# A change to a kernel

A Trainium2 kernel in Tile. Each change is traced through the code before it is run; then its result is given, and at the end why.

## The inputs

From the reference program:

~~~python
D_MODEL = 1024
BATCH = 1
SEQ = 1024
DEPTH = 1
DEC_BATCH = 8
DEC_SEQ = 8
PAST_LEN = 8192
PAGE_SIZE = 128
D_INNER = D_MODEL
HEAD_DIM = 64
N_HEADS = D_INNER // HEAD_DIM
N_GROUPS = 2
HEADS_PER_GROUP = N_HEADS // N_GROUPS
D_STATE = 128
CONV_WIDTH = 4
CONV_DIM = D_INNER + 2 * N_GROUPS * D_STATE
SSD_CHUNK = 128
D_POOL = D_MODEL // 2
POOL_WINDOWS = (2, 4, 8, 16)
N_POOL_GROUPS = len(POOL_WINDOWS)
POOL_GROUP = D_POOL // N_POOL_GROUPS
POOL_HIST = max(POOL_WINDOWS) - 1
N_BRANCHES = 2
EPS = 1e-6
IN_SPLITS = (D_INNER, CONV_DIM, N_HEADS, D_POOL, D_POOL, N_BRANCHES * D_MODEL)
D_IN_PROJ = sum(IN_SPLITS)
IN_OFFSETS = tuple(int(v) for v in np.cumsum(IN_SPLITS)[:-1])
kernel_name = 'hybrid_ssd_pool_gated_decoder_step'
F32 = jnp.float32
_first_inputs = setup_inputs
_narrow_inputs = setup_inputs
~~~

The reference program's inputs, by name, type and shape:

~~~text
x_prompt: float32 [1, 1024, 1024]
x_sample: float32 [8, 8, 1024]
state_conv: float32 [1, 8, 3, 1536]
state_ssm: float32 [1, 8, 16, 64, 128]
state_pool: float32 [1, 8, 15, 512]
norm_pre: float32 [1, 1024]
w_in: float32 [1, 1024, 5648]
conv_w: float32 [1, 4, 1536]
conv_b: float32 [1, 1536]
dt_bias: float32 [1, 16]
a_log: float32 [1, 16]
d_skip: float32 [1, 16]
ssm_norm: float32 [1, 1024]
w_branch_a: float32 [1, 1024, 1024]
pool_mix: float32 [1, 4, 128, 128]
pool_scale: float32 [1, 512]
w_branch_b: float32 [1, 512, 1024]
w_out: float32 [1, 1024, 1024]
norm_post: float32 [1, 1024]
~~~

## The kernel

This version passes the check below. Parts that the changes do not touch are left out, as marked.

~~~python
from collections import defaultdict
from contextlib import ExitStack
import concourse.bass as bass
import concourse.tile as tile
from concourse import mybir
from concourse._compat import with_exitstack
from concourse.masks import make_identity
F32 = mybir.dt.float32
F32R = mybir.dt.float32r
I32 = mybir.dt.int32
AF = mybir.ActivationFunctionType
ALU = mybir.AluOpType
D_MODEL = 1024
KD = 8
LP = 1024
DB, DS = 8, 8
NS = DB * DS
LT = LP + NS
CHUNKS = ((0, 256), (256, 640), (640, LT))
CTILES = ((0, 1), (2, 3, 4), (5, 6, 7, 8))
EPS = 1e-6
C_Z, C_X, C_B, C_C, C_DT, C_U, C_G, C_GA, C_GB = 0, 1024, 2048, 2304, 2560, 2576, 3088, 3600, 4624
WINDOWS = (2, 4, 8, 16)
HIST = 15
# ... lines 25 to 36 left out
):
# ... lines 38 to 45 left out
    px = ctx.enter_context(tc.tile_pool(name="px", bufs=2, space=bass.MemoryType.PSUM))
# ... lines 47 to 52 left out
    def zt(shape=(128, LT), dt=F32):
        for s in big:
            if s.free:
                s.free -= 1
                t = s.pool.tile(list(shape), dt, tag=s.tag, name=nm(s.tag))
                owner[id(t)] = (s, t)
                return t
        raise AssertionError("no slot is free")
    def zfree(*ts):
        for t in ts:
            owner.pop(id(t))[0].free += 1
    def rt(n=384):
        return rp.tile([128, 512], F32, tag="r", name=nm("r"))[:, 0:n]
    def mt(shape, dt=F32):
        return sm.tile(shape, dt, tag="m", name=nm("m"))
    def ct(shape, name, dt=F32):
        return cst.tile(shape, dt, name=name)
    def bank(tag):
        return px.tile([128, 512], F32, tag=tag, name=nm(tag))
    def tiny(shape):
        return sm.tile(shape, F32, tag="t", name=nm("t"))
# ... lines 74 to 76 left out
    def bc(ap, n):
        return ap.unsqueeze(len(ap.shape)).to_broadcast(list(ap.shape) + [n])
    main, pe, post = [], defaultdict(list), defaultdict(list)
    def at(slot, fn, *args, key=1):
        post[slot].append((key, len(post[slot]), fn, args))
    def at_pe(slot, fn, *args):
        pe[slot].append((fn, args))
    mtags = ["m0"]
    def psum_main():
        t = mtags.pop(0)
        mtags.append(t)
        return bank(t)
    class Slab:
        def __init__(self, src, col, kn):
            self.src, self.col, self.kn = src, col, kn
        def dma(self):
# ... lines 93 to 103 left out
    def group3(slab, c, rhs):
        a, b = CHUNKS[c]
        box = {}
        def emit():
            ps = box["ps"] = psum_main()
            for k in range(slab.kn):
                for p in range(3):
                    nc.tensor.matmul(ps[:, 0:b - a], slab.w(k, p), rhs(k, p)[:, a:b], start=k == 0 and p == 0,
                                     stop=k == slab.kn - 1 and p == 2)
        main.append(emit)
        t = len(main) - 1
        if all(s is not slab for _, s in slabs):
            slabs.append((t, slab))
        return t, box
    ident = ct([128, 128], "ident")
    make_identity(nc, ident)
# ... lines 120 to 134 left out
    def stl(shape, tag, bufs):
        return cur["s"].tile(shape, F32, tag=tag, bufs=bufs, name=nm(tag))
    half = ct([128, 9], "half")
    nc.gpsimd.memset(half, -0.5)
    def rsqrt(dst, ssq, n, scale):
        nc.gpsimd.tensor_scalar(dst, ssq, scale, EPS, op0=ALU.mult, op1=ALU.add)
        nc.gpsimd.tensor_tensor(dst, dst, half[0:n, 0:dst.shape[1]], op=ALU.pow)
    npre = zt((128, D_MODEL))
    xts = []
    def load_x(t):
        n = 128 if t < 8 else NS
        xt = zt((128, D_MODEL))
        nc.sync.dma_start(xt[0:n], rows[t])
        xts.append(xt)
    def head_norm(t):
        n = 128 if t < 8 else NS
        xt = xts[t]
        sq = tiny([128, 1])
        rs = tiny([128, 1])
        xn = s1.tile([128, D_MODEL], F32, tag="xn", bufs=4, name=nm("xn"))
        nc.scalar.activation(xn[0:n], xt[0:n], AF.Square, accum_out=sq[0:n])
        rsqrt(rs[0:n], sq[0:n], n, 1.0 / D_MODEL)
        if t not in (3, 5, 7):
            nc.vector.scalar_tensor_tensor(xn[0:n], xt[0:n], rs[0:n], npre[0:n], op0=ALU.mult, op1=ALU.mult)
        else:
            nc.gpsimd.tensor_scalar(xn[0:n], xt[0:n], rs[0:n], None, op0=ALU.mult)
            nc.gpsimd.tensor_tensor(xn[0:n], xn[0:n], npre[0:n], op=ALU.mult)
        zfree(xt)
        return xn
    def head_T(t, xn):
        n = 128 if t < 8 else NS
        for hf in range(2):
            ps = bank("xb")
            for k in range(4):
                kk = 4 * hf + k
                nc.tensor.transpose(ps[:, k * 128:k * 128 + n], xn[0:n, kk * 128:kk * 128 + 128], ident[0:n, 0:n])
            src = ps.rearrange("p (k n) -> p k n", k=4)[:, :, 0:n]
            sl = slice(128 * t, 128 * t + n)
# ... lines 173 to 181 left out
    ba = mt([128, 2, 16])
# ... lines 183 to 189 left out
    def consts():
# ... lines 191 to 200 left out
        nc.gpsimd.tensor_tensor(i2, ident[0:32, 0:16], ident[0:32, 16:32], op=ALU.add)
    pbox = {}
    def params_dma():
        prow = pbox["p"] = mt([72, 128])
# ... lines 205 to 216 left out
        nc.sync.dma_start(bias_b, dt_bias[0].partition_broadcast(128))
        nc.sync.dma_start(na, a_log[0].partition_broadcast(128))
    def params_T():
        ps = bank("pst")
        nc.tensor.transpose(ps[:, 0:72], pbox["p"], ident[0:72, 0:72])
        nc.vector.tensor_scalar(par[:, 0:60], ps[:, 0:60], 0.5, None, op0=ALU.mult)
        nc.vector.tensor_copy(par[:, 60:72], ps[:, 60:72])
    def hist_T():
        for hf in range(2):
            ps = bank("pst")
            for i in range(6):
                nc.tensor.transpose(ps[:, 24 * i:24 * i + 24], pbox["h", hf][:, 128 * i:128 * i + 128], ident[0:24, 0:24])
            nc.vector.tensor_copy(histc[hf], ps[:, 0:144].rearrange("p (i k) -> p i k", i=6))
        nc.scalar.activation(na, na, AF.Exp)
        nc.vector.tensor_scalar(na, na, -1.0, None, op0=ALU.mult)
    X, Bt, Ct = [None] * 8, [None] * 2, [None] * 2
    class Conv:
        def __init__(self, i):
            self.i, self.slab = i, Slab(w_in[0], C_X + 128 * i, 8)
            self.R, self.A = {}, {}
        def alloc(self):
            o = self.o = zt()
            i = self.i
            if i < 8:
                X[i] = o
            elif i < 10:
                Bt[i - 8] = o
            else:
# ... lines 245 to 254 stand in the diff
            w = n if c < 2 else n + 88
            ps = box["ps"]
            if c == 0:
                self.alloc()
            R = self.R[c] = rt(3 + w)
# ... lines 260 to 266 stand in the diff
                Rs = R[:, 3 + n:].rearrange("p (b q) -> p b q", q=11)
                nc.gpsimd.tensor_copy(Rs[:, :, 0:3], histc[i // 6][:, i % 6].rearrange("p (b k) -> p b k", b=8))
                nc.scalar.copy(Rs[:, :, 3:11], ps[:, n:n + NS].rearrange("p (b t) -> p b t", b=8))
                nc.gpsimd.tensor_copy(coll[:, i, 0:3], R[:, n:n + 3])
# ... lines 271 to 276 stand in the diff
            a, b = CHUNKS[c]
            n = min(b, LP) - a
            A = self.A[c]
            T = rt(A.shape[1])
            nc.scalar.activation(T, A, AF.Tanh)
            nc.vector.scalar_tensor_tensor(self.o[:, a:a + n], T[:, 0:n], 1.0, A[:, 0:n], op0=ALU.add, op1=ALU.mult)
            if c == 2:
                v = lambda t: bass.AP(t.tensor, t[:, n + 3:n + 4].offset, [list(t.ap[0]), [11, 8], [1, 8]])
                nc.vector.scalar_tensor_tensor(self.o[:, LP:LT].rearrange("p (b t) -> p b t", b=8), v(T), 1.0, v(A),
                                               op0=ALU.add, op1=ALU.mult)
    dtv = ct([128, 9, 16], "dtv")
    acm = ct([128, 9, 16], "acm")
    dte = ct([128, 9, 16], "dte")
    cdec = ct([128, 9, 16], "cdec")
    dscr = dp.tile([2, 16, LT], F32, name="dscr")
    class DtStep:
        def load(self):
            self.raw = mt([128, 8, 16])
            nc.sync.dma_start(self.raw, w_in[0].rearrange("(k p) e -> p k e", p=128)[:, :, C_DT:C_DT + 16])
        def conv(self):
            self.st = s1.tile([128, 8, 128], F32R, tag="dst", name="dst")
            nc.gpsimd.memset(self.st.bitcast(F32), 0.0)
            split(self.st[:, :, 0:16], self.st[:, :, 16:32], self.raw)
        def group(self, c):
            a, b = CHUNKS[c]
            box = {}
            def emit():
                ps = box["ps"] = psum_main()
# ... lines 305 to 310 left out
            at(t + 1, self.evac, c, box)
            if c == 2:
                at_pe(t + 2, self.tok)
                at(t + 2, self.softplus)
                at_pe(t + 4, self.cums)
                at(t + 4, self.cums_post)
                at_pe(t + 5, self.rowsT)
# ... lines 318 to 320 left out
        def evac(self, c, box):
            a, b = CHUNKS[c]
            if c == 0:
                self.dtr = zt((32, LT))
            nc.scalar.copy(self.dtr[:, a:b], box["ps"][0:32, 0:b - a])
        def tok(self):
            pd = self.pd = bank("pst")
# ... lines 328 to 331 left out
            zfree(self.dtr)
        def softplus(self):
            self.tmp = zt((128, 5, 9, 16))
# ... lines 335 to 347 left out
            nc.vector.scalar_tensor_tensor(dtv, v, 0.0, e, op0=ALU.max, op1=ALU.add)
            nc.vector.tensor_tensor(v, dtv, na.unsqueeze(1).to_broadcast([128, 9, 16]), op=ALU.mult)
        def cums(self):
            ps = self.pc = bank("pst")
# ... lines 352 to 355 left out
        def cums_post(self):
            ps = self.pc
            flat = lambda a: a.rearrange("p t h -> p (t h)")
            nc.vector.tensor_copy(flat(acm), ps[:, 0:144])
            nc.scalar.activation(flat(cdec), ps[:, 144:288], AF.Exp)
            nc.vector.tensor_tensor(flat(dte), ps[:, 144:288], flat(acm), op=ALU.subtract)
            nc.scalar.activation(dte, dte, AF.Exp)
        def rowsT(self):
            self.pr = [bank("pst"), bank("pst"), bank("pyo")]
            for c in range(8):
                nc.tensor.matmul(self.pr[c // 4][0:16, 128 * (c % 4):128 * (c % 4) + 128], self.adt[:, c], tri, start=True, stop=True)
            nc.tensor.matmul(self.pr[2][0:16, 0:NS], self.adt[0:64, 8], btri[0:64, 0:64], start=True, stop=True)
            zfree(self.tmp)
        def rows_post(self):
            self.act, self.eat = zt((16, LT)), zt((16, LT))
            for i, p in enumerate(self.pr):
                n = 512 if i < 2 else NS
                sl = slice(512 * i, 512 * i + n)
                nc.vector.tensor_copy(self.act[:, sl], p[0:16, 0:n])
                nc.scalar.activation(self.eat[:, sl], p[0:16, 0:n], AF.Exp)
        def store(self):
            nc.sync.dma_start(dscr[0], self.act)
            nc.sync.dma_start(dscr[1], self.eat)
            zfree(self.act, self.eat)
    BCs = {}
    class Unit:
        def __init__(self, c, u):
            self.c, self.u, self.g = c, u, u // 2
# ... lines 384 to 404 stand in the diff
            B, C = Bt[self.g][:, cols], Ct[self.g][:, cols]
            nc.tensor.transpose(p[:, 256:384], B, ident)
            nc.tensor.matmul(p[:, 384:512], B, C, start=True, stop=True)
        def bc_post(self, c):
            p = self.pb
            BC = BCs[c, self.g] = mt([128, 2, 128])
# ... lines 411 to 417 stand in the diff
                self.E = stl([128, 2, 128], "se", 4)
                for q in range(2):
                    src = dscr[1, self.hd, self.cols].rearrange("(i q) l -> q i l", q=2)[q]
                    nc.sync.dma_start(self.E[64 * q:64 * q + 64], src.partition_broadcast(64))
        def xT(self):
            p = self.px = bank("xb")
            for i in range(2):
                nc.tensor.transpose(p[:, 128 * i:128 * i + 128], X[2 * self.u + i][:, self.cols], ident)
# ... lines 426 to 437 stand in the diff
                hh = 4 * self.u + h
                nc.scalar.activation(A[:, h], A[:, h], AF.Relu, bias=acm[:, self.c, hh:hh + 1], scale=-1.0)
            nc.scalar.activation(A, A, AF.Exp, scale=-1.0)
        def mask(self):
            A = self.A
            nc.vector.tensor_tensor(A, A, BCs[self.c, self.g][:, 1].unsqueeze(1).to_broadcast([128, 4, 128]), op=ALU.mult)
        def mats(self):
            py = self.py = bank("pyo")
            XX, A = self.XX, self.A
            hs = hst[:, self.u]
            for i in range(2):
                for q in range(2):
                    nc.tensor.matmul(py[64 * q:64 * q + 64, 128 * i:128 * i + 128], XX[:, 0, 2 * i + q], A[:, 2 * i + q], start=True, stop=True)
            if self.c:
                for i in range(2):
                    nc.tensor.matmul(py[:, 256 + 128 * i:384 + 128 * i], hs[:, 128 * i:128 * i + 128], Ct[self.g][:, self.cols], start=True, stop=True)
            self.ps = bank("pst")
            nc.tensor.matmul(self.ps[:, 0:256], BCs[self.c, self.g][:, 0], XX[:, 1].rearrange("p h q -> p (h q)"), start=True, stop=True)
        def state(self):
            hs = hst[:, self.u]
            if self.c == 0:
                nc.vector.tensor_copy(hs, self.ps[:, 0:256])
            else:
                hv = hs.rearrange("p (h q) -> p h q", h=4)
                nc.gpsimd.tensor_tensor(hv, hv, bc(cdec[:, self.c, self.hd], 64), op=ALU.mult)
                nc.vector.tensor_tensor(hs, hs, self.ps[:, 0:256], op=ALU.add)
        def out(self):
# ... lines 465 to 469 left out
            for i in range(2):
                j = 2 * self.u + i
                xv = X[j][:, self.cols]
                nc.vector.scalar_tensor_tensor(xv, xv, dsk[:, j:j + 1], self.E[:, i] if self.c else py[:, 128 * i:128 * i + 128],
                                               op0=ALU.mult, op1=ALU.add)
        def endT(self):
            p = self.pe = bank("pst")
            for i in range(2):
                nc.tensor.transpose(p[:, 128 * i:128 * i + 128], hst[:, self.u, 128 * i:128 * i + 128], ident)
        def end(self):
            so = mt([128, 2, 128])
# ... lines 481 to 484 left out
    SC = slice(LP, LT)
    smp = {}
    zs = ct([128, 8, NS], "zs")
    def common_a():
        for q in range(2):
            src = dscr[1, :, SC].rearrange("(i q) l -> q i l", q=2)[q]
            nc.sync.dma_start(es[64 * q:64 * q + 64], src.partition_broadcast(64))
        M = smp["M"] = zt((64, 16, NS))
        nc.sync.dma_start(M, dscr[0, :, SC].partition_broadcast(64))
    def common_b():
        M = smp["M"]
        nc.vector.tensor_tensor(M, M, bc(acm[0:64, 8], NS), op=ALU.subtract)
        nc.vector.tensor_scalar(M, M, 0.0, None, op0=ALU.min)
        nc.scalar.activation(M, M, AF.Exp)
    def common_pe(g):
        p = smp["p"] = bank("pst")
        nc.tensor.transpose(p[0:64, 0:128], Bt[g][:, SC], ident)
        nc.tensor.matmul(p[0:64, 128:192], Bt[g][:, SC], Ct[g][:, SC], start=True, stop=True)
    def common_post(g):
        p, M = smp["p"], smp["M"]
        bst = smp["B", g] = ct([64, 128], f"bst{g}")
        nc.scalar.copy(bst, p[0:64, 0:128])
        cs = smp["C", g] = ct([128, NS], f"cs{g}")
        nc.scalar.copy(cs, Ct[g][:, SC])
        cm = mt([64, 64])
        nc.vector.tensor_tensor(cm, p[0:64, 128:192], btri[0:64, 0:64], op=ALU.mult)
        mg_ = M[:, 8 * g:8 * g + 8]
        nc.vector.tensor_tensor(mg_, mg_, cm.unsqueeze(1).to_broadcast([64, 8, NS]), op=ALU.mult)
    class Pair:
# ... lines 514 to 530 stand in the diff
        def T(self):
# ... lines 532 to 552 stand in the diff
            for b in range(8):
                nc.tensor.matmul(py[:, 64 + 8 * b:72 + 8 * b], self.hT[:, b], cs[:, 8 * b:8 * b + 8], start=True, stop=True)
            self.pn = [bank("pyo"), bank("pst")]
            for hf in range(2):
                nc.tensor.matmul(self.pn[hf], xs[:, 1].rearrange("p h q -> p (h q)"),
                                 self.K[:, 4 * hf:4 * hf + 4].rearrange("p b n -> p (b n)"), start=True, stop=True)
        def out(self):
            j, py = self.j, self.py
            tm = mt([128, NS])
            xv = X[j][:, SC]
            nc.vector.tensor_tensor(tm, py[:, 64:128], es[:, j], op=ALU.mult)
            nc.vector.tensor_tensor(tm, py[:, 0:64], tm, op=ALU.add)
            nc.vector.scalar_tensor_tensor(xv, xv, dsk[:, j:j + 1], tm, op0=ALU.mult, op1=ALU.add)
            for hf in range(2):
                hv = self.h0[:, 4 * hf:4 * hf + 4].rearrange("p b n -> p (b n)")
                nc.vector.tensor_tensor(hv, hv, self.pn[hf], op=ALU.add)
        def store(self):
            j = self.j
            nc.sync.dma_start(ssm_s[0, :, 2 * j:2 * j + 2].rearrange("b h p n -> (h p) b n"), self.h0)
    class ZTile:
        def __init__(self, j):
            self.j, self.slab = j, Slab(w_in[0], C_Z + 128 * j, 8)
        def group(self, c):
            t, box = group3(self.slab, c, hrhs)
            at(t + 1, self.gate, c, box, key=2)
            return t
        def gate(self, c, box):
            a, b = CHUNKS[c]
            n = min(b, LP) - a
            ps = box["ps"]
            T = rt(b - a)
            nc.scalar.activation(T, ps[:, 0:b - a], AF.Tanh, scale=0.5)
            nc.vector.scalar_tensor_tensor(T[:, 0:n], T[:, 0:n], 1.0, ps[:, 0:n], op0=ALU.add, op1=ALU.mult)
            xv = X[self.j][:, a:a + n]
            nc.vector.scalar_tensor_tensor(xv, xv, 0.5, T[:, 0:n], op0=ALU.mult, op1=ALU.mult)
            if c == 2:
                nc.vector.scalar_tensor_tensor(zs[:, self.j], T[:, n:n + NS], 1.0, ps[:, n:n + NS], op0=ALU.add, op1=ALU.mult)
    yhl = {}
    class Norm:
        def __init__(self, g):
            self.g = g
        def place(self, sq, rs, sc):
# ... lines 595 to 600 stand in the diff
                for i in range(4):
                    at(sc[c][i * len(sc[c]) // 4], self.scale, c, i, key=3)
        def squares(self, c):
            a, b = CHUNKS[c]
            s = self.s = rt(b - a)
            nc.scalar.activation(s, X[4 * self.g][:, a:b], AF.Square)
            for i in range(1, 4):
                q = rt(b - a)
                nc.scalar.activation(q, X[4 * self.g + i][:, a:b], AF.Square)
# ... lines 610 to 625 stand in the diff
            for i, t in enumerate(CTILES[c]):
                n = 128 if t < 8 else NS
                nc.tensor.matmul(p[:, 128 * i:128 * i + n], self.rs[0:n, t:t + 1].to_broadcast([n, 128]), ident[0:n, 0:n], start=True, stop=True)
        def scale(self, c, i):
            a, b = CHUNKS[c]
            j = 4 * self.g + i
            if c == 0:
                yhl[j] = (zt(dt=F32R), zt(dt=F32R))
            v = rt(b - a)
            nc.vector.scalar_tensor_tensor(v, X[j][:, a:b], sn(j), self.pb[:, 0:b - a], op0=ALU.mult, op1=ALU.mult)
            split(yhl[j][0][:, a:b], yhl[j][1][:, a:b], v)
            if c == 2:
                zfree(X[j])
    mg = [None] * 8
    def yrhs(k0):
        return lambda k, p: yhl[k0 + k][1 if p == 1 else 0]
    def branch_a0(m):
        slab = Slab(w_branch_a[0, 0:512], 128 * m, 4)
        def fin(c, box):
            a, b = CHUNKS[c]
            if c == 0:
                mg[m] = zt()
            nc.vector.tensor_copy(mg[m][:, a:b], box["ps"][:, 0:b - a])
        for c in range(3):
            t, box = group3(slab, c, yrhs(0))
            at(t + 1, fin, c, box, key=2)
    sgs = {}
    def gate_a(m):
# ... lines 654 to 660 stand in the diff
            at(t + 1, fin, c, box, key=2)
        return t
    def branch_a1(m):
        slab = Slab(w_branch_a[0, 512:1024], 128 * m, 4)
        def fin(c, box):
            a, b = CHUNKS[c]
# ... lines 667 to 672 stand in the diff
        return t
    inv = ct([128, 4, 16], "inv")
    pool = {}
    def pool_setup():
        pr = pool["r"] = zt((120, 512))
        nc.sync.dma_start(pr, state_pool[0].rearrange("b k c -> (b k) c"))
        pi = mt([128, 16], I32)
        pf = mt([128, 16])
        nc.gpsimd.iota(pi, [[1, 16]], base=1, channel_multiplier=0)
        nc.gpsimd.tensor_copy(pf, pi)
        for k, w in enumerate(WINDOWS):
            nc.vector.tensor_scalar(inv[:, k], pf, float(w), None, op0=ALU.min)
        nc.vector.reciprocal(inv, inv)
    def pool_T():
        p = bank("pst")
        for k in range(4):
            nc.tensor.transpose(p[:, 120 * k:120 * k + 120], pool["r"][:, 128 * k:128 * k + 128], ident[0:120, 0:120])
        for k in range(0, 4, 2):
            h = sm.tile([128, 2, 120], F32, tag="hist", bufs=2, name=nm("histp"))
            nc.vector.tensor_copy(h, p[:, 120 * k:120 * k + 240].rearrange("p (k n) -> p k n", k=2))
            pool["h", k], pool["h", k + 1] = h[:, 0], h[:, 1]
        zfree(pool["r"])
    yb = {}
    class Pool:
        def __init__(self, k):
            self.k, self.w = k, WINDOWS[k]
            self.us, self.gs = Slab(w_in[0], C_U + 128 * k, 8), Slab(w_in[0], C_G + 128 * k, 8)
            self.sg = None
        def u_groups(self):
            for c in range(3):
                t, box = group3(self.us, c, hrhs)
                if c == 0:
                    at(t, self.load, key=5)
                    at(t + 2, self.mixw)
                at(t + 1, self.windows, c, box, key=2)
                if c == 2:
                    at_pe(t + 4, self.stT)
                    at(t + 4, self.st, key=2)
            return t
        def load(self):
            self.raw = mt([128, 128])
            nc.sync.dma_start(self.raw, pool_mix[0, self.k])
        def mixw(self):
            self.pm = mt([128, 2, 128], F32R)
            split(self.pm[:, 0], self.pm[:, 1], self.raw)
        def windows(self, c, box):
            k, w, ps = self.k, self.w, box["ps"]
            a, b = CHUNKS[c]
            n = min(b, LP) - a
            if c == 0:
                self.hi, self.lo = zt(dt=F32R), zt(dt=F32R)
            hi, lo = self.hi, self.lo
            U = rt(HIST + n)
            if c == 0:
                nc.gpsimd.memset(U[:, 0:HIST], 0.0)
            else:
                m = CHUNKS[c - 1][1] - CHUNKS[c - 1][0]
# ... lines 730 to 732 left out
            if c == 2:
                Us = self.Us = mt([128, 8, 23])
                nc.gpsimd.tensor_copy(Us[:, :, 0:HIST], pool["h", k].rearrange("p (b t) -> p b t", b=8))
                nc.scalar.copy(Us[:, :, HIST:23], ps[:, n:n + NS].rearrange("p (b t) -> p b t", b=8))
                cs = self.cs = mt([128, 8, HIST])
                nc.gpsimd.tensor_copy(cs, Us[:, :, 8:23])
            S, s = U, 1
            while s < w:
                e = 2 * s - 1
                T = rt(HIST + n)
                nc.vector.tensor_tensor(T[:, e:], S[:, e:], S[:, e - s:HIST + n - s], op=ALU.add)
                S = T
# ... lines 745 to 753 left out
            if c == 2:
                S, s = Us, 1
                while s < w:
                    e = 2 * s - 1
                    T = mt([128, 8, 23])
                    nc.vector.tensor_tensor(T[:, :, e:], S[:, :, e:], S[:, :, e - s:23 - s], op=ALU.add)
                    S = T
# ... lines 761 to 765 left out
        def stT(self):
            p = self.p = bank("pst")
            nc.tensor.transpose(p[0:HIST, 0:128], self.U[:, 384:384 + HIST], ident)
            nc.tensor.transpose(p[0:120, 128:256], self.cs.rearrange("p b t -> p (b t)"), ident)
        def st(self):
            o, k, p = mt([120, 2, 128]), self.k, self.p
# ... lines 772 to 780 left out
        def silu(self, c, box):
            a, b = CHUNKS[c]
            if c == 0:
                self.sg = zt()
            nc.scalar.activation(self.sg[:, a:b], box["ps"][:, 0:b - a], AF.Silu)
        def mix_groups(self):
            box = {}
            def emit():
                for c, (a, b) in enumerate(CHUNKS):
# ... lines 790 to 797 left out
        def out(self, box):
            k = self.k
            zfree(self.hi, self.lo)
            yb[k] = (zt(dt=F32R), zt(dt=F32R))
            for c, (a, b) in enumerate(CHUNKS):
# ... lines 803 to 805 left out
            zfree(self.sg)
    sgb = [None] * 8
    def gate_b(m):
        slab = Slab(w_in[0], C_GB + 128 * m, 8)
        def fin(c, box):
            a, b = CHUNKS[c]
            if c == 0:
                sgb[m] = zt()
            nc.scalar.activation(sgb[m][:, a:b], box["ps"][:, 0:b - a], AF.Sigmoid)
        for c in range(3):
            t, box = group3(slab, c, hrhs)
            at(t + 1, fin, c, box, key=2)
        return t
    mhl = [None] * 8
    def branch_b(m):
        slab = Slab(w_branch_b[0], 128 * m, 4)
        def fin(c, box):
            a, b = CHUNKS[c]
# ... lines 824 to 826 left out
            if c == 2:
                zfree(sgb[m])
        for c in range(3):
            t, box = group3(slab, c, lambda k, p: yb[k][1 if p == 1 else 0])
            at(t + 1, fin, c, box, key=2)
        return t
    def msplit(m):
        hi, lo = zt(dt=F32R), zt(dt=F32R)
        split(hi, lo, mg[m])
        mhl[m] = (hi, lo)
        zfree(mg[m])
    cv = [Conv(i) for i in range(12)]
# ... lines 839 to 842 left out
        if t + 4 < 9:
            load_x(t + 4)
        head_T(t, xns[t])
    load_x(0)
    nc.sync.dma_start(npre, norm_pre[0].partition_broadcast(128))
    load_x(1)
    cv[0].slab.dma()
    load_x(2)
    load_x(3)
    params_dma()
    xns[0] = head_norm(0)
    xns[1] = head_norm(1)
    norm_T(0)
    cv[0].slab.conv()
    cv[1].slab.dma()
    norm_T(1)
    seq0 = []
    for c in range(3):
        for i in range(2):
            seq0.append(cv[i].group(c))
    at_pe(1, norm_T, 2)
    at_pe(1, cv[1].slab.conv)
    at_pe(1, params_T)
    at_pe(2, norm_T, 3)
    at_pe(2, norm_T, 4)
    at_pe(3, norm_T, 5)
    at_pe(3, norm_T, 6)
# ... lines 870 to 876 stand in the diff
    at(2, hist_dma, key=5)
    at(5, zfree, npre, key=9)
# ... lines 879 to 898 stand in the diff
        for c in range(3):
# ... lines 900 to 906 stand in the diff
        s0_ctx.__exit__(None, None, None)
        cur["c"] = tc.tile_pool(name="s1", bufs=1, side="right")
        cur["s"] = cur["c"].__enter__()
    at(9, open_s, key=9)
    def swap_s():
# ... lines 912 to 919 stand in the diff
            zts[j].group(c)
    def gate_s(j):
# ... lines 922 to 937 stand in the diff
    at(p5, tags, "m0", "pyo", key=9)
    for m in range(8):
# ... lines 940 to 951 stand in the diff
    at(p6 - 1, free_y, 0, key=9)
    p7 = len(main)
    def conv_state(hf):
        p0, p1 = bank("xb"), bank("xb")
        so = zt((27, 768))
        for i in range(6):
            dst = (p0 if i < 4 else p1)
            nc.tensor.transpose(dst[0:27, 128 * (i % 4):128 * (i % 4) + 128], coll[:, 6 * hf + i], ident)
        nc.scalar.copy(so[:, 0:512], p0[0:27])
        nc.scalar.copy(so[:, 512:768], p1[0:27, 0:256])
        sl = slice(768 * hf, 768 * hf + 768)
        nc.sync.dma_start(conv_p[0, 0, :, sl], so[0:3])
        nc.sync.dma_start(conv_s[0].rearrange("b k c -> (b k) c")[:, sl], so[3:27])
        zfree(so)
    at(p7 - 1, free_y, 1, key=9)
    at_pe(p7, conv_state, 0)
    at_pe(p7 + 1, conv_state, 1)
    at(p7 - 8, pool_setup, key=5)
    at_pe(p7 - 4, pool_T)
    pls = [Pool(k) for k in range(4)]
    pls[0].u_groups()
    pls[0].g_groups()
    for k in range(1, 4):
        pls[k].u_groups()
        pls[k - 1].mix_groups()
        pls[k].g_groups()
    gate_b(0)
# ... lines 979 to 1001 left out
    def wo_dma(k):
        wraw[k] = [rt(512), rt(512)]
        for e in range(2):
            nc.sync.dma_start(wraw[k][e], w_out[0, 128 * k:128 * k + 128, 512 * e:512 * e + 512])
    def wo_conv(k):
        for e in range(2):
            es_ = slice(512 * e, 512 * e + 512)
            split(Whi[k][:, es_], Wlo[k][:, es_], wraw[k][e])
    at(p8, open_t, key=0)
    for k in range(2):
        at(p8, wo_dma, k, key=4)
# ... lines 1013 to 1018 left out
    def free_yb():
        for k in range(4):
            zfree(*yb[k])
    at(p9 - 1, free_yb, key=9)
    for m in range(3, 8):
        at(p9, msplit, m, key=9)
    npost = {}
    def npost_dma():
        npost["t"] = zt((128, D_MODEL))
        nc.sync.dma_start(npost["t"], norm_post[0].partition_broadcast(128))
    at(p9, npost_dma, key=10)
    class Out:
        def __init__(self, t):
            self.t = t
            self.off = 0 if t < 8 else 64
            self.r = slice(self.off, self.off + (128 if t < 8 else NS))
        def mats(self, e, box, ks):
# ... lines 1036 to 1038 left out
            for k in ks:
                for lh, rh in ((0, Whi), (1, Whi), (0, Wlo)):
                    nc.tensor.matmul(box["ps"], mhl[k][lh][:, a:a + 128], rh[k][:, 512 * e:512 * e + 512],
                                     start=k == 0 and lh == 0 and rh is Whi, stop=k == 7 and rh is Wlo)
        def tail(self, t, e, box):
            at(t + 1, self.half, e, box, key=1)
            if e:
                at(t + 1, self.fin, key=2)
        def place(self):
            for e in range(2):
                box = {}
                main.append(lambda e=e, box=box: self.mats(e, box, range(8)))
                t = len(main) - 1
                if e == 0:
                    at(t, self.load, key=5)
                self.tail(t, e, box)
        def load(self):
            self.x = zt((128, D_MODEL))
            nc.sync.dma_start(self.x[self.r], rows[self.t])
        def half(self, e, box):
            r = self.r
            if e == 0:
                self.o, self.sq, self.rs = zt((128, D_MODEL)), tiny([128, 2]), tiny([128, 1])
            es_ = slice(512 * e, 512 * e + 512)
            ps = box["ps"]
            nc.scalar.activation(self.o[r, es_], ps[r], AF.Square, accum_out=self.sq[r, e:e + 1])
            nc.vector.tensor_tensor(self.o[r, es_], ps[r], npost["t"][r, es_], op=ALU.mult)
        def fin(self):
            r, rs, sq = self.r, self.rs, self.sq
            nc.gpsimd.tensor_tensor(rs[r], sq[r, 0:1], sq[r, 1:2], op=ALU.add)
            nc.gpsimd.tensor_scalar(rs[r], rs[r], 1.0 / D_MODEL, EPS, op0=ALU.mult, op1=ALU.add)
            nc.gpsimd.tensor_tensor(rs[r], rs[r], half[r, 0:1], op=ALU.pow)
            for e in range(2):
                es_ = slice(512 * e, 512 * e + 512)
                nc.vector.scalar_tensor_tensor(self.o[r, es_], self.o[r, es_], rs[r], self.x[r, es_], op0=ALU.mult, op1=ALU.add)
                nc.sync.dma_start(outs[self.t][:, es_], self.o[r, es_])
            zfree(self.x, self.o)
# ... lines 1076 to 1079 left out
    for o, e, box in boxes:
        if e == 0:
            at(p9 + 1, o.load, key=5)
        o.tail(p9 + 1, e, box)
    at(p9 - 1, tags, "m0", "pyo", "xb", "pst", key=9)
    for t in range(2, 9):
        ot[t].place()
    sl = slabs
    for n in range(2, len(sl)):
        tp_, prev = sl[n - 1]
        t_conv = tp_ if n > 2 else 4
        at(t_conv, sl[n][1].conv, nc.gpsimd if sl[n][0] < p5 else nc.vector, key=3)
        if n + 1 < len(sl):
            at(t_conv, sl[n + 1][1].dma, key=4)
# ... lines 1094 to 1105 left out
def kernel(**inputs):
# ... lines 1107 to 1113 left out
    for name in _INS:
        a = _np.ascontiguousarray(inputs[name])
        arrays[f"in_{name}_dram"] = a
        args.append(nc.dram_tensor(f"in_{name}_dram", a.shape, _mybir.dt.from_np(a.dtype), kind="ExternalInput").ap())
    for i, (shape, dtype) in enumerate(_OUTS):
        dt = _mybir.dt.from_np(_np.dtype(dtype))
        args.append(nc.dram_tensor(f"out_{i}_dram", shape, dt, kind="ExternalOutput").ap())
# ... lines 1121 to 1124 left out
~~~

## The check

Each version is built for the chip and then run in the instruction-level simulator with its race detector on. The run must end, and the outputs must be finite and agree with the reference within bounds. A version can fail by a data race, a semaphore race, a deadlock, NaN or inf, wrong values, a read of memory that it has not written, or a refusal by the build. The simulator fills memory that was never written with NaN and refuses most reads of bytes that still belong to an earlier tile. Tile gives a tile its slot at its first write; tiles of one tag take their slots in the order in which the code first writes them, while other ready work may be reordered; a deadlock over slots is found when the kernel is built.

## Change 1, to the kernel above

~~~diff
--- before.py
+++ after.py
@@ -245,10 +245,11 @@
                 Ct[i - 10] = o
         def group(self, c):
             t, box = group3(self.slab, c, hrhs)
-            at(t + 1, self.taps, c, box, key=2)
-            at(t + 2, self.fin, c, key=1)
+            at(t + 1, self.evac, c, box, key=0)
+            at(t + 2, self.taps, c, key=2)
+            at(t + 3, self.fin, c, key=1)
             return t
-        def taps(self, c, box):
+        def evac(self, c, box):
             a, b = CHUNKS[c]
             i = self.i
             n = min(b, LP) - a
@@ -260,7 +261,7 @@
             if c == 0:
                 nc.gpsimd.memset(R[:, 0:3], 0.0)
             else:
-                m = self.A[c - 1].shape[1]
+                m = CHUNKS[c - 1][1] - CHUNKS[c - 1][0]
                 nc.gpsimd.tensor_copy(R[:, 0:3], self.R[c - 1][:, m:m + 3])
             nc.scalar.copy(R[:, 3:3 + n], ps[:, 0:n])
             if c == 2:
@@ -271,6 +272,9 @@
                 nc.gpsimd.tensor_copy(coll[:, i, 3:27].rearrange("p (b k) -> p b k", b=8), Rs[:, :, 8:11])
             A = self.A[c] = rt(w)
             nc.scalar.activation(A, R[:, 0:w], AF.Identity, bias=cb(i), scale=cw(0, i))
+        def taps(self, c):
+            i, R, A = self.i, self.R[c], self.A[c]
+            w = A.shape[1]
             for k in range(1, 4):
                 nc.vector.scalar_tensor_tensor(A, R[:, k:k + w], cw(k, i), A, op0=ALU.mult, op1=ALU.add)
         def fin(self, c):
@@ -384,21 +388,23 @@
             self.cols = slice(128 * c, 128 * c + 128)
             self.hd = slice(4 * u, 4 * u + 4)
         def place(self, t):
-            at(t - 2, self.load_a, key=-5)
-            at(t - 2, self.decay, key=9)
+            at(t - 4, self.load_a, key=-5)
+            at(t - 3, self.decay, key=9)
             at(t - 1, self.load_e, key=-4)
-            at(t - 1, self.mask, key=0)
+            at(t - 2, self.mask, key=1)
             if self.u % 2 == 0 and self.c == 0:
-                at_pe(t - 2, self.bcT, 0)
-                at(t - 2, self.bc_post, 0, key=3)
-            at_pe(t - 1, self.xT)
-            at(t - 1, self.prep, key=3)
+                at_pe(t - 4, self.bcT, 0)
+                at(t - 4, self.bc_post, 0, key=3)
+            at_pe(t - 2, self.xT)
+            at(t - 2, self.prep, key=1)
+            if self.u % 2 == 0 and self.c < 7:
+                at(t - 2, self.bc_post, self.c + 1, key=1)
             at_pe(t, self.mats)
-            at(t, self.state, key=4)
-            at(t, self.out, key=5)
+            at(t, self.state, key=3)
+            at(t, self.out, key=4)
             if self.c == 7:
-                at_pe(t + 1, self.endT)
-                at(t + 1, self.end)
+                at_pe(t + 2, self.endT)
+                at(t + 2, self.end)
         def bcT(self, c, p=None):
             p = self.pb = bank("xb") if p is None else p
             cols = slice(128 * c, 128 * c + 128)
@@ -411,7 +417,11 @@
             nc.scalar.copy(BC[:, 0], p[:, 256:384])
             nc.vector.tensor_tensor(BC[:, 1], p[:, 384:512], tri, op=ALU.mult)
         def load_a(self):
-            self.A = stl([128, 4, 128], "sa", 6)
+            if self.g and self.c % 5 > 2:
+                q = 512 * (self.u % 2)
+                self.A = smp["z"][self.c % 5 - 3][:, q:q + 512].rearrange("p (h l) -> p h l", h=4)
+            else:
+                self.A = stl([128, 4, 128], "sa", 6)
             nc.sync.dma_start(self.A, dscr[0, self.hd, self.cols].partition_broadcast(128))
         def load_e(self):
             if self.c:
@@ -426,12 +436,14 @@
             if self.u % 2 == 0 and self.c < 7:
                 self.bcT(self.c + 1, p)
         def prep(self):
-            XX = self.XX = stl([128, 2, 4, 64], "sx", 4)
+            if self.g and self.c % 3 == 2:
+                self.XX = rt(512).rearrange("p (a h q) -> p a h q", a=2, h=4)
+            else:
+                self.XX = stl([128, 2, 4, 64], "sx", 4)
+            XX = self.XX
             p = self.px
             nc.vector.tensor_tensor(XX[:, 0], p[:, 0:256].rearrange("p (h q) -> p h q", h=4), bc(dtv[:, self.c, self.hd], 64), op=ALU.mult)
             nc.gpsimd.tensor_tensor(XX[:, 1], XX[:, 0], bc(dte[:, self.c, self.hd], 64), op=ALU.mult)
-            if self.u % 2 == 0 and self.c < 7:
-                self.bc_post(self.c + 1)
         def decay(self):
             A = self.A
             for h in range(4):
@@ -514,17 +526,24 @@
         def __init__(self, j):
             self.j, self.g = j, j // 4
         def place(self, t):
-            at(t - 2, self.load, key=5)
-            at_pe(t - 1, self.T)
-            at(t - 1, self.prep, key=1)
+            at(t - 4, self.load, key=-5)
             at_pe(t, self.mats)
-            at(t, self.out, key=1)
+            at_pe(t - 2, self.T)
+            at(t - 2, self.prep, key=1)
+            at(t - 1, self.bk, key=-1)
+            if self.j % 4 == 0:
+                at_pe(t - 1, self.xT)
+                at(t - 1, self.xprep, key=0)
+            at(t, self.out, key=3)
             at(t + 1, self.store, key=5)
         def load(self):
             j = self.j
-            self.h0 = stl([128, 8, 128], "h0", 4)
+            zv = lambda i: smp["z"][i][:, 0:1024].rearrange("p (b n) -> p b n", b=8)
+            self.h0 = zv(j % 6 - 4) if j % 6 > 3 else stl([128, 8, 128], "h0", 4)
+            self.hT = zv(2) if j % 3 == 2 else None
             nc.sync.dma_start(self.h0, state_ssm[0, :, 2 * j:2 * j + 2].rearrange("b h p n -> (h p) b n"))
-            if j % 4 == 0:
+        def bk(self):
+            if self.j % 4 == 0:
                 smp["K"] = stl([64, 8, 128], "bk", 1)
                 nc.vector.tensor_tensor(smp["K"], smp["B", self.g].unsqueeze(1).to_broadcast([64, 8, 128]), bc(bm, 128), op=ALU.mult)
             self.K = smp["K"]
@@ -532,21 +551,27 @@
             self.pt = [bank("xb"), bank("xb")]
             for b in range(8):
                 nc.tensor.transpose(self.pt[b // 4][:, 128 * (b % 4):128 * (b % 4) + 128], self.h0[:, b], ident)
-            self.px = bank("pst")
-            nc.tensor.transpose(self.px[0:64, 0:128], X[self.j][:, SC], ident)
+        def xT(self):
+            p = self.px = bank("pst")
+            for i in range(4):
+                nc.tensor.transpose(p[0:64, 128 * i:128 * i + 128], X[self.j + i][:, SC], ident)
+        def xprep(self):
+            xs = smp["xs"] = smp["z"][3][0:64, 0:1024].rearrange("p (a h q) -> p a h q", a=2, h=8)
+            hh = slice(8 * self.g, 8 * self.g + 8)
+            nc.vector.tensor_tensor(xs[:, 0], self.px[0:64].rearrange("p (h q) -> p h q", h=8), bc(dtv[0:64, 8, hh], 64), op=ALU.mult)
+            nc.vector.tensor_tensor(xs[:, 1], xs[:, 0], bc(dte[0:64, 8, hh], 64), op=ALU.mult)
         def prep(self):
             j = self.j
-            hT = self.hT = stl([128, 8, 128], "hT", 2)
+            if self.hT is None:
+                self.hT = stl([128, 8, 128], "hT", 2)
+            hT = self.hT
             for hf in range(2):
                 nc.scalar.copy(hT[:, 4 * hf:4 * hf + 4], self.pt[hf].rearrange("p (b n) -> p b n", b=4))
-            xs = self.xs = mt([64, 2, 2, 64])
-            hh = slice(2 * j, 2 * j + 2)
-            nc.vector.tensor_tensor(xs[:, 0], self.px[0:64, 0:128].rearrange("p (h q) -> p h q", h=2), bc(dtv[0:64, 8, hh], 64), op=ALU.mult)
-            nc.vector.tensor_tensor(xs[:, 1], xs[:, 0], bc(dte[0:64, 8, hh], 64), op=ALU.mult)
             dec = es[:, j].rearrange("p (b t) -> p b t", t=8)[:, :, 7]
             nc.gpsimd.tensor_tensor(self.h0, self.h0, bc(dec, 128), op=ALU.mult)
         def mats(self):
-            j, cs, xs = self.j, smp["C", self.g], self.xs
+            j, cs = self.j, smp["C", self.g]
+            xs = smp["xs"][:, :, 2 * (j % 4):2 * (j % 4) + 2]
             py = self.py = bank("pyo")
             for q in range(2):
                 nc.tensor.matmul(py[64 * q:64 * q + 64, 0:NS], xs[:, 0, q], smp["M"][:, 2 * j + q], start=True, stop=True)
@@ -595,6 +620,7 @@
             for c in range(3):
                 at(sq[c], self.squares, c, key=3)
                 at_pe(sq[c] + 1, self.sums, c)
+                at(sq[c] + 1, self.collect, c, key=0)
             at(rs, self.rstd, key=1)
             for c in range(3):
                 at_pe(sc[c][0], self.spread, c)
@@ -610,16 +636,21 @@
                 nc.vector.tensor_tensor(s, s, q, op=ALU.add)
         def sums(self, c):
             a, b = CHUNKS[c]
-            if c == 0:
-                self.p = bank("pst")
+            self.p = bank("pst")
             for i, t in enumerate(CTILES[c]):
                 n = 128 if t < 8 else NS
                 nc.tensor.matmul(self.p[0:n, t:t + 1], self.s[:, 128 * i:128 * i + n], ones[:, 0:1], start=True, stop=True)
+        def collect(self, c):
+            if c == 0:
+                self.rs = tiny([128, 9])
+                nc.vector.memset(self.rs[64:128, 8:9], 1.0)
+            t = CTILES[c]
+            m = t[-1] if c == 2 else t[-1] + 1
+            nc.vector.tensor_copy(self.rs[:, t[0]:m], self.p[:, t[0]:m])
+            if c == 2:
+                nc.vector.tensor_copy(self.rs[0:64, 8:9], self.p[0:64, 8:9])
         def rstd(self):
-            rs = self.rs = tiny([128, 9])
-            nc.vector.memset(rs, 1.0)
-            nc.vector.tensor_copy(rs[:, 0:8], self.p[:, 0:8])
-            nc.vector.tensor_copy(rs[0:64, 8:9], self.p[0:64, 8:9])
+            rs = self.rs
             rsqrt(rs, rs, 128, 1.0 / 512)
         def spread(self, c):
             p = self.pb = bank("xb")
@@ -654,7 +685,9 @@
         slab = Slab(w_in[0], C_GA + 128 * m, 8)
         def fin(c, box):
             a, b = CHUNKS[c]
-            s = sgs[m, c] = rt(b - a)
+            if m == 0 and c == 0:
+                sgs["z"] = zt()
+            s = sgs[m, c] = rt(b - a) if m else sgs["z"][:, a:b]
             nc.scalar.activation(s, box["ps"][:, 0:b - a], AF.Sigmoid)
         for c in range(3):
             t, box = group3(slab, c, hrhs)
@@ -667,6 +700,8 @@
             v = mg[m][:, a:b]
             nc.vector.tensor_tensor(v, box["ps"][:, 0:b - a], v, op=ALU.add)
             nc.vector.tensor_tensor(v, v, sgs[m, c], op=ALU.mult)
+            if m == 0 and c == 2:
+                zfree(sgs["z"])
         for c in range(3):
             t, box = group3(slab, c, yrhs(4))
             at(t + 1, fin, c, box, key=2)
@@ -870,7 +905,7 @@
     at_pe(4, hist_T)
     at_pe(4, norm_T, 7)
     at_pe(4, norm_T, 8)
-    at(0, cv[2].slab.dma, key=5)
+    at(0, cv[8].slab.dma, key=5)
     at(0, consts, key=9)
     dts = DtStep()
     at(3, dts.load, key=5)
@@ -879,20 +914,26 @@
     at(5, dts.conv, key=5)
     for c in range(3):
         dts.group(c)
-    for i in (2, 3, 8, 10):
+    for i in (8, 10, 2, 3):
         for c in range(3):
             cv[i].group(c)
     p2 = len(main)
-    for i in (4, 5, 6, 7, 9, 11):
+    for i in (9, 11, 4, 5, 6, 7):
         for c in range(3):
             cv[i].group(c)
     for n in range(16):
-        Unit(n // 2, n % 2).place(p2 + 2 + n)
+        Unit(n // 2, n % 2).place(p2 + 3 + n)
     at(p2 + 4, common_a, key=6)
     at(p2 + 6, common_b, key=6)
     at_pe(p2 + 7, common_pe, 0)
     at(p2 + 7, common_post, 0, key=6)
-    at(p2 + 18, lambda: zfree(Bt[0], Ct[0]), key=9)
+    def reuse(g):
+        zfree(Bt[g], Ct[g])
+        if g == 0:
+            smp["z"] = [zt(), zt()]
+        else:
+            smp["z"] += [zt(), zt()]
+    at(p2 + 19, reuse, 0, key=9)
     p3 = len(main)
     zts = [ZTile(j) for j in range(8)]
     for j in range(4):
@@ -900,7 +941,7 @@
             zts[j].group(c)
     for c in range(8):
         for q in range(2):
-            Unit(c, 2 + q).place(p3 + 2 + c)
+            Unit(c, 2 + q).place(p3 + 3 + c)
     at_pe(p3 + 3, common_pe, 1)
     at(p3 + 3, common_post, 1, key=6)
     def open_s():
@@ -912,8 +953,8 @@
         cur["c"].__exit__(None, None, None)
         smp["ctx"] = tc.tile_pool(name="s2", bufs=1, side="right")
         cur["s"] = smp["ctx"].__enter__()
-        zfree(Bt[1], Ct[1])
-    at(p3 + 9, swap_s, key=9)
+        reuse(1)
+    at(p3 + 11, swap_s, key=-9)
     p4 = len(main)
     for j in range(4, 8):
         for c in range(3):
@@ -922,16 +963,17 @@
         xv = X[j][:, SC]
         nc.vector.scalar_tensor_tensor(xv, xv, 0.5, zs[:, j], op0=ALU.mult, op1=ALU.mult)
     for j in range(8):
-        Pair(j).place(p3 + 12 + j)
-        at(p3 + max(12 + j, 3 * j + 3), gate_s, j, key=8)
+        Pair(j).place(p3 + 15 + j)
+        at(p3 + max(15 + j, 3 * j + 3), gate_s, j, key=8)
     def end_s():
         smp["ctx"].__exit__(None, None, None)
         sb_ctx.__exit__(None, None, None)
-        zfree(smp["M"])
+        zfree(smp["M"], *smp["z"])
         zq = ctx.enter_context(tc.tile_pool(name="zq", bufs=ZQ, side="right"))
         big.append(Slots(zq, "q", ZQ))
-    at(p3 + 20, end_s, key=9)
-    Norm(0).place((p3 + 15, p3 + 16, p3 + 17), p3 + 18, ((p3 + 21,), (p3 + 22,), (p3 + 23,)))
+    at(p3 + 23, end_s, key=9)
+    Norm(0).place((p3 + 15, p3 + 17, p3 + 19), p3 + 22, ((p3 + 24,), (p3 + 25,), (p3 + 26,)))
+    gate_a(0)
     p5 = len(main)
     def tags(*t):
         mtags[:] = list(t)
@@ -940,12 +982,12 @@
         branch_a0(m)
     p6 = len(main)
     for m in range(8):
-        gate_a(m)
         if m:
+            gate_a(m)
             branch_a1(m - 1)
     branch_a1(7)
     n1 = Norm(1)
-    n1.place((p5 + 2, p5 + 5, p5 + 8), p5 + 12, ((p6, p6 + 1), (p6 + 2, p6 + 3), (p6 + 4, p6 + 5)))
+    n1.place((p5 + 4, p5 + 7, p5 + 10), p5 + 14, ((p6,), (p6 + 1,), (p6 + 2,)))
     def free_y(g):
         for j in range(4 * g, 4 * g + 4):
             zfree(*yhl[j])
~~~

### Trace

1. Hunks in order.
- Conv: `taps` splits into `evac` (t+1, key 0) and `taps` (t+2, key 2); `fin` moves to t+3 (key 1). Tag "r"; `m` now comes from `CHUNKS`.
- Unit: stages move earlier, `endT` later; `bc_post(c+1)` gets its own entry. A may live in `smp["z"]`, XX in `rt(512)`. Tags "sa", "sx", "m", "r"; banks xb, pst.
- Pair: load at t-4, T/prep at t-2, `bk` at t-1. `xT`/`xprep` run once per group. h0, hT and xs borrow `smp["z"]`.
- Norm: a pst bank per chunk, `collect` into `rs`, `rstd` reduced.
- gate_a(0)/branch_a1(0): sigmoids held in one zt, `sgs["z"]`.
- Schedule: Conv order, first slab dma, Unit/Pair/Norm slots, `reuse`, `swap_s` key -9, `end_s`.

2. Slot numbers. `seq0` gives 6 groups, dts 3, four Convs 12, so p2 = 21. Six Convs give p3 = 39, ZTile 0-3 give p4 = p3+12, ZTile 4-7 reach p3+24, and gate_a(0) makes p5 = p3+27. The emission loop is left out; the printed names fit PE work first, then post work sorted by key.

3. Conv: does `evac` use anything that moved? It still sets w, R and A; `taps` recovers `w = A.shape[1]` and R from `self.R[c]`. For c = 1, m = 256 and for c = 2, m = 384, what A's width was, since the 88 extra columns exist only at c = 2. `fin` reads A after `taps` one slot earlier. A now spans to the third slot, with R, A, T allocated per slot. Live at T's write are about three A and two R. The count for "r" is left out, but no printed cycle arises.

4. Is each Conv output ready for its Unit? cv8 occupies 9-11, cv10 12-14, cv2 15-17, cv3 18-20. Unit(0,0) has t = 24; its `bcT` at 20 needs B0 and C0 chunk 0, finished at 12 and 15. Unit(0,1) does `xT` at 23; cv3 chunk 0 finishes at 21. In group 1, cv7 runs 36-38 and finishes at 39, 40, 41. Unit(0,3) `xT` is at 40, c=2 at 42, c=5 at 45. All closed. The first slab after `seq0` is cv8, third in `slabs`, and `at(0, cv[8].slab.dma, key=5)` matches it.

5. BCs: is the mask early? BCs[c+1] is made at t(c)-2, after `xT` wrote columns 256:512 of the same bank through `self.bcT(self.c + 1, p)`. In group 0 the next mask is two slots later, in group 1 one slot later. At c = 0 `bc_post(0)` is at t-4. `self.pb` is rebound only at the later `xT`. Order holds.

6. Tag "sa", 6 slots. Group 1 loads two Units per slot, and after the mats of chunk c the live chunks are c+1 to c+4, eight tiles. Chunks 3 and 4 go to z. Window 0-3 leaves 6, window 1-4 leaves 4, window 4-7 leaves 6. It fits. "sx" (4): live are c+1 and c+2, at most four tiles.

7. Does `smp["z"]` exist in time? `reuse(0)` is at p2+19 = p3+1; the first z use is c = 3, load at p3+3+3-4 = p3+2. Bt[0]/Ct[0] are last read by Unit(7,1) mats at p2+18. The halves `q = 512 * (u % 2)` stay inside 1088 columns and do not overlap. Each read is of bytes the DMA wrote.

8. Pool swap. `swap_s` at p3+11 key -9 follows Unit(7) at p3+10, whose mats and out are the last "s1" accesses; `endT` at p3+12 reads hst. Pair 0 loads at p3+11 key -5, after the swap. z[2], z[3] come from Bt[1]/Ct[1], read last at p3+10.

9. Pair aliases. h0 of j = 4, 5 is z[0], z[1], loaded at p3+15 and p3+16, long after the Units. hT of j = 2 and 5 is z[2]: j=2 mats at p3+17, j=5 prep at p3+18. xs in z[3] is written at p3+14 and p3+18; j=3 mats in slot p3+18 is PE work ahead of that post work. The slice `2 * (j % 4)` picks the heads of X[j], because hh starts at 8g. `xT` at p3+18 reads X[4..7] samples before `out` of j=4 at p3+19. "h0" 4: j=6 loads at p3+17, j=0 stores at p3+16. "bk" 1: j=4 rewrites after j=3's mats. `bk` for j=3 binds K at p3+17, before the new one.

10. Could bank pst stall? Slot p3+18 takes three with two buffers: pn of j=3, px of j=4, then sums(1). The third waits for a release. `collect` (key 0) needs it, and `out` of j=3 is key 3. But `xprep`, also key 0 and inserted earlier, releases px first, so sums proceeds without `out`. No cycle. Slots p3+16 and p3+20 take two.

11. Norm. `collect` covers columns 0:2, 2:5, 5:8 and rows 0:64 of column 8; `nc.vector.memset(self.rs[64:128, 8:9], 1.0)` fills the rest, so `rsqrt` sees no unwritten byte. Each sums bank is read only where its chunk wrote. squares(2) at p3+19 reads X[0..3] samples, gated by p3+18. Gate 7 waits for zs: gate_s(7) is at p3+24 key 8, zs at key 2. Norm(1) squares(2) is at p5+10.

12. Scale and branches. Norm(0) scale at p3+24 to 26 precedes branch_a0 at p3+27; `end_s` at p3+23 key 9 follows the store of j=7 at key 5. Norm(1) scale fills p6 to p6+2 while gate_a(1) runs; branch_a1(0) begins at p6+3. For a one-element sc, `i * len // 4` is 0.

13. Does zt run out? At p6 the peak counts 4 X, 8 mg, 8 yhl = 20, and `sgs["z"]` makes 21, freed after branch_a1(0) c=2. Capacity is left out. In the output stage 16 mhl, npost and x/o of two tiles make 21 in passing code, though `open_t` is unseen, so this stays open rather than a finding.

14. Weighing. No printed line gives a race, an unwritten read or wrong indexing. The riskiest new access is the z reuse for A, h0, hT and xs; `at(p2 + 19, reuse, 0, key=9)` against the p3+2 load closes it, with the loads and preps placed after the prior readers. Remaining doubt lies in unseen slot counts for zt, "m" and "r". The forecast is a pass.

Verdict before the run: it passes the check (chance of passing: 80 in 100).

### Result

The version passed the check.

## Why change 1 passed

A near version deadlocked:

~~~text
DeadlockException: Deadlock detected!
Tile bk_559_3635 (needed by I-3636, InstTensorTensor from kernel.py::543) is waiting for a slot of tag 'bk' of pool 's2' (bufs=1); all of that tag's slots are held by bk_524_3426.
Tile pyo_570_3672 (needed by I-3673, InstMatmult from kernel.py::568) is waiting for a slot of tag 'pyo' of pool 'px' (bufs=2); all of that tag's slots are held by pyo_552_3582, pyo_553_3593.
If the tiles on a line above must be live at the same time, raise bufs= for their tag or give some of them another tag.
  line 1148, in kernel: with _tile.TileContext(nc) as tc:
~~~

From that version to this one (the hunks that bear on the fault; 5 others are left out):

~~~diff
--- before.py
+++ after.py
@@ -531,4 +531,8 @@
             at_pe(t - 2, self.T)
             at(t - 2, self.prep, key=1)
+            at(t - 1, self.bk, key=-1)
+            if self.j % 4 == 0:
+                at_pe(t - 1, self.xT)
+                at(t - 1, self.xprep, key=0)
             at(t, self.out, key=3)
             at(t + 1, self.store, key=5)
@@ -539,5 +543,6 @@
             self.hT = zv(2) if j % 3 == 2 else None
             nc.sync.dma_start(self.h0, state_ssm[0, :, 2 * j:2 * j + 2].rearrange("b h p n -> (h p) b n"))
-            if j % 4 == 0:
+        def bk(self):
+            if self.j % 4 == 0:
                 smp["K"] = stl([64, 8, 128], "bk", 1)
                 nc.vector.tensor_tensor(smp["K"], smp["B", self.g].unsqueeze(1).to_broadcast([64, 8, 128]), bc(bm, 128), op=ALU.mult)
~~~

The easiest place to break was tag `bk`, which has one slot: `stl([64, 8, 128], "bk", 1)`. Pair 4 rewrites it, and pairs 0 to 3 read the old tile in `mats`.

In the near version the `if j % 4 == 0:` block stood inside `load`, placed by `at(t - 4, self.load, key=-5)`. For j = 4, t = p3+19, so the write came at p3+15. The slot is free only after pair 3's `mats` at p3+18. The message shows the rest: `bk_559_3635` waits for `bk_524_3426`, and `pyo_570_3672` waits for `pyo_552_3582` and `pyo_553_3593`. The last two are likely pair 0's `py` and `pn[0]`, and `pyo_570` pair 1's `py`. Pair 0's `out` (p3+15, key 3) would free them, but it is vector work written after the blocked `bk` write, so the `mats` of pairs 1 to 3 never run.

Now `at(t - 1, self.bk, key=-1)` writes at p3+18, in a slot whose PE work holds pair 3's `mats`, and after pair 2's `out` at p3+17 has freed `pyo`. The rule comes from the message and the code: with bufs=1 and a fixed engine order, the releasing work must not stand behind the waiting write. Nothing here ran on a chip.

The trace in hindsight. The forecast was right. Step 9 decided it: "`bk` for j=3 binds K at p3+17, before the new one" and "j=4 rewrites after j=3's mats" hold, since t = p3+19 for j = 4 and `bk` comes at p3+18. It did not follow the vector queue to `out` and the `pyo` banks, and step 14 named the `smp["z"]` reuse as riskiest, so the near fault's place was closed but not weighed. Steps 3 and 13 rested on left-out lines for the "r" and zt counts, and step 2 took the emission order (PE first, then post by key) from names; the pass settles that the slots suffice in the build, and agrees with that order.

To carry over. When a change moves loads earlier, check every single-buffer tile written in the moved function: its write must not precede, on an engine that issues its work in the order written (as under `tc.manual_schedule()`), the work that lets the old tile's last reader run.
